# A change to a kernel

A Trainium2 kernel in raw Bass. Each change is traced through the code before it is run; then its result is given, and at the end why.

## The inputs

From the reference program:

~~~python
D_MODEL = 1024
BATCH = 1
SEQ = 256
DEPTH = 2
PLE_DIM = 256
N_HEADS = 16
HEAD_DIM = 64
ATT_DIM = N_HEADS * HEAD_DIM
NSA_KV_HEADS = 4
NSA_KV_DIM = NSA_KV_HEADS * HEAD_DIM
CMP_BLOCK = 32
CMP_STRIDE = 16
CMP_HIDDEN = 256
SEL_BLOCK = 64
SEL_TOPN = 16
WINDOW = 512
NSA_Q_BLOCK = 64
NSA_PROJ = ATT_DIM + 6 * NSA_KV_DIM + 3 * N_HEADS
MOBA_KV_HEADS = 4
MOBA_KV_DIM = MOBA_KV_HEADS * HEAD_DIM
MOBA_BLOCK = 256
MOBA_TOPK = 3
MOBA_Q_BLOCK = 16
N_GROUPS = 4
EXPERTS_PER_GROUP = 8
N_EXPERTS = N_GROUPS * EXPERTS_PER_GROUP
TOPK_IN_GROUP = 2
D_EXPERT = 128
NORM_EPS = 1e-6
FORCED_SCORE = 1e9
DEPTH_2 = 4
N_MIXERS = 3
N_SUB = 3
D_FF = 2816
MACARON_W = 0.5
N_A = (DEPTH_2 + 2) // 3
N_B = (DEPTH_2 + 1) // 3
N_C = DEPTH_2 // 3
N_A_VRES = max(N_A - 1, 0)
RW_HEAD = 64
RW_HEADS = D_MODEL // RW_HEAD
RW_DECAY_LORA = max(32, int(round(1.8 * D_MODEL ** 0.5 / 32)) * 32)
RW_AAA_LORA = max(32, int(round(1.8 * D_MODEL ** 0.5 / 32)) * 32)
RW_GN_EPS = 64e-5
MB_GROUPS = 8
def setup_inputs(seed=0):
    out = dict(first_inputs(seed))
    for name, value in second_inputs(seed + 1).items():
        if name != "x":
            out[name + "_2"] = value
    return out
def setup_inputs(seed=0):
    import zlib
    import numpy as np
    out = dict(_drawn_inputs(seed))
    spreads = {}
    factors = {'a_ck_pos': 3.877,
     'k_norm_shared': 2.956,
     'b_q_norm': 2.739,
     'moe_b_expert': 2.916,
     'rw_w1_2': 8.0,
     'rw_w2_2': 8.0,
     'rw_a0_2': 8.0,
     'rw_k_k_2': 4.356,
     'rw_k_a_2': 4.149,
     'rw_ln_w_2': 7.653,
     'rw_ln_b_2': 8.0,
     'rw_v0_2': 8.0,
     'rw_v1_2': 3.424,
     'rw_v2_2': 3.397,
     'mb_conv_b_2': 8.0,
     'mb_D_2': 5.038,
     'mb_norm_g_2': 5.744,
     'sw_q_norm_2': 8.0,
     'sw_k_norm_2': 8.0,
     'sw_sinks_2': 200.0}
    for name, (base, spread) in spreads.items():
        noise = np.random.default_rng([zlib.crc32(name.encode()), seed]).standard_normal(out[name].shape)
        drawn = base * np.exp(spread * noise) if base else spread * noise
        out[name] = jnp.asarray(drawn.astype(out[name].dtype))
    for name, factor in factors.items():
        out[name] = (out[name] * factor).astype(out[name].dtype)
    return out
~~~

## The kernel

This version passes the check below. Parts that the changes do not touch are left out, as marked.

~~~python
# ... lines 1 to 4 stand in the diff
from concourse.alu_op_type import AluOpType as ALU
F32 = mybir.dt.float32
FR = mybir.dt.float32r
I32 = mybir.dt.int32
ACT = mybir.ActivationFunctionType
AX = mybir.AxisListType
T = 256
D = 1024
KD = 8
SLOT = 3072
NSLOT = 4
PIECE = 1024
NPIECE = 8
# ... lines 18 to 24 left out
    cols, at = {}, 0
# ... lines 26 to 81 left out
        at = self.cols
# ... lines 83 to 86 left out
        at = self.size
# ... lines 88 to 92 left out
        for at, rows, cols, fn in self.params:
# ... lines 94 to 97 left out
        for at, rows, cols, fn in self.chunks:
# ... lines 99 to 148 left out
        self.sem, self.count, self.value, self.counted = sem, 0, {}, False
    def up(self, *events, by=1):
        self.count += by
        for event in events:
            self.value[event] = self.count
        return self.sem, by
# ... lines 155 to 160 left out
    def then_inc(self, sem, by):
        return self
# ... lines 163 to 165 left out
    def wait_ge(self, sem, value):
        if self.real is not None and value > self.seen.get(sem.name, 0):
            self.real.wait_ge(sem, value)
            self.seen[sem.name] = value
# ... lines 170 to 214 left out
        self.at, self.off, self.rows, self.cols, self.dst, self.freed = at, off, rows, cols, dst, []
class Piece:
    def __init__(self, at, raw, hi, lo, chunk, by, old, after):
        self.at, self.raw, self.hi, self.lo, self.chunk = at, raw, hi, lo, chunk
        self.by, self.old, self.after = by, old, after
# ... lines 220 to 226 left out
        self.ms, self.pieces, self.due = ms, pieces, due
class Lin:
    def __init__(self, st, name, kt, groups):
        self.st, self.name, self.kt, self.groups = st, name, kt, groups
# ... lines 231 to 233 left out
class Stage:
    pass
def build_program(nc, stop=None):
# ... lines 237 to 241 left out
    def sb(name, cols, dt=F32, rows=128):
        return ctx.enter_context(nc.sbuf_tensor(name, [rows, cols], dt))
    signals = []
    def signal(name):
        signals.append(Signal(ctx.enter_context(nc.semaphore(name))))
        return signals[-1]
    product, scored, turned, summed, small = (signal(n) for n in ("product", "scored", "turned", "summed", "small"))
    w_hi, x_hi, a_out, a_step = (signal(n) for n in ("w_hi", "x_hi", "a_out", "a_step"))
    w_lo_v, x_lo, v_out, x_new, v_ada, v_step = (
        signal(n) for n in ("w_lo_v", "x_lo", "v_out", "x_new", "v_ada", "v_step"))
    w_lo_g, g_step = signal("w_lo_g"), signal("g_step")
# ... lines 253 to 273 left out
    with ExitStack() as other:
        def sc(name, cols, dt):
            return other.enter_context(nc.sbuf_tensor(name, [128, cols], dt))
# ... lines 277 to 280 left out
        hx = sc("hx", 4096, FR)
    with ExitStack() as other:
        other.enter_context(nc.sbuf_tensor("below_hz", [128, 4096], F32))
# ... lines 284 to 298 left out
    in_hx = lambda k: (Hh[:, k, :], Hl[:, k, :])
# ... lines 300 to 332 left out
        at = len(chunks)
# ... lines 334 to 342 left out
    def piece(raw, c, slot, by, after):
        at = npieces[0]
        npieces[0] += 1
        n = 1
        for d in raw.shape[1:]:
            n *= d
        hi, lo = (wp[:, (2 * slot + j) * PIECE:(2 * slot + j) * PIECE + n] for j in range(2))
        if len(raw.shape) == 3:
            hi, lo = (a.rearrange("p (k n) -> p k n", k=raw.shape[1]) for a in (hi, lo))
        p = Piece(at, raw, hi, lo, c, by, slot_user.get(slot), after)
        slot_user[slot] = p
        c.freed += [({"v": w_lo_v, "g": w_lo_g}[who], ("piece", at)) for who in by]
        return p
    class Weights:
# ... lines 357 to 363 left out
        def one(self, raw, c):
            slot = self.slots[self.n % len(self.slots)]
            self.n += 1
            by = "g" if self.lead and self.n % 2 else "vg" if self.share else "v"
            return piece(raw, c, slot, by, self.after), slot
        def pieces(self, specs):
# ... lines 370 to 397 left out
        def take(self, n):
            early = []
            if len(self.ahead) < n:
                early = self.more(max(n, len(self.slots)) - len(self.ahead))
# ... lines 402 to 404 left out
        def lin(self, name):
            N, K, _ = self.specs[self.si]
            self.si += 1
            parts, groups, done = max(1, K // 1024), [], 0
            while done < N // 128:
                got, early = self.take(parts)
# ... lines 411 to 415 left out
        def tokens(self):
            got, early = self.take(self.specs[self.si][1] // 512)
# ... lines 418 to 420 left out
    def split_hi(e, pieces):
        for p in pieces:
            if p.after is not None:
                e.wait_ge(*p.after[0][p.after[1]])
            if p.old is not None:
                e.wait_ge(*product["used", p.old.at])
            e.wait_ge(*landed(p.chunk))
            e.act(p.hi, p.raw, ACT.Copy).then_inc(*w_hi.up(("piece", p.at)))
    def split_lo_v(e, pieces):
        for p in pieces:
            if "v" in p.by:
                e.wait_ge(*w_hi["piece", p.at])
                e.tt(p.share(p.lo, "v"), p.share(p.raw, "v"), p.share(p.hi, "v"), ALU.subtract).then_inc(
                    *w_lo_v.up(("piece", p.at)))
    def split_lo_g(e, pieces):
        for p in pieces:
            if "g" in p.by:
                e.wait_ge(*w_hi["piece", p.at])
                e.tt(p.share(p.lo, "g"), p.share(p.raw, "g"), p.share(p.hi, "g"), ALU.subtract).then_inc(
                    *w_lo_g.up(("piece", p.at)))
    def split_ready(e, p):
        e.wait_ge(*w_hi["piece", p.at])
        if "v" in p.by:
            e.wait_ge(*w_lo_v["piece", p.at])
        if "g" in p.by:
            e.wait_ge(*w_lo_g["piece", p.at])
    def mm3(e, out, w, x, start, stop):
        e.mm(out, w[0], x[0], start, False, skip=True)
        e.mm(out, w[0], x[1], False, False, skip=True)
        return e.mm(out, w[1], x[0], False, stop, skip=True)
    def lin_pe(e, lin, x, ready, freed, behind=lambda m: None):
        for g in lin.groups:
            for n, m in enumerate(g.ms):
# ... lines 454 to 456 left out
                for part, p in enumerate(g.pieces):
                    split_ready(e, p)
                    for k in range(kk):
                        c = part * kk + k
                        sig, event = ready(c)
# ... lines 462 to 468 left out
    def squares_dve(e, lin, dst, at=0):
# ... lines 470 to 474 left out
    def squares_act(e, lin, dst, sq3, at=0):
        for g in lin.groups:
            split_hi(e, g.due)
# ... lines 478 to 480 left out
    def only_split(split):
        def run(e, lin):
# ... lines 483 to 499 stand in the diff
                      ALU.add).then_inc(*x_new.up((lin.st, m), (lin.st, lin.name, m)))
# ... lines 501 to 511 left out
    def norm_act(e, st):
        for k in range(KD):
            e.wait_ge(*x_new[st - 1, k])
# ... lines 515 to 528 left out
        ps = bk.take(e, (st, "scale"), (v_out, (st, "scale")))
# ... lines 530 to 604 left out
    def ada_dve(e, i):
        w = ada[i][2].dst.rearrange("p (k n) -> p k n", k=8)
        acc = [ada_acc[:, n * 384:(n + 1) * 384] for n in range(2)]
        for k in range(2, 8):
            if k < 4:
                e.wait_ge(*a_step["ada", i, k % 2])
            else:
                e.wait_ge(*v_ada["part", i, k - 2])
            e.stt(acc[k % 2], w[:, k, :], cact[:, k:k + 1], acc[k % 2], ALU.mult, ALU.add).then_inc(
                *v_ada.up(("part", i, k), ("read", i)))
        e.wait_ge(*v_ada["part", i, 7])
        e.tt(acc[0], acc[0], acc[1], ALU.add).then_inc(*v_ada.up(("acc", i)))
    def ada_pe(e, i):
        ps = bk.take(e, ("ada", i), (v_ada, ("mods", i)))
# ... lines 619 to 621 left out
        ins.then_inc(*summed.up(("ada", i)))
    def ada_mods_dve(e, i):
        l, c, _ = ada[i]
# ... lines 625 to 644 stand in the diff
                fetch(("v", "vg", "g"))
            if u % 2 and pend is not None:
                g.summed[u], pend = pend, None
            if u >= first and u != first and u + 1 < units or first == u == 0:
                fetch(("v", "vg", "g"))
            if u % 2 == 0 and u >= first:
                pend = g.ada[u] = plan_ada()
            if first == u > 0:
                fetch(("v", "vg", "g"))
        assert len(g.pieces) == units
        return g
# ... lines 656 to 658 left out
    def part(halves, c):
        return [a[:, c:c + 128] for a in halves]
    def glu_pe(e, g, ready, hooks=(), cw=None):
        st = g.st
        bk.use([4, 5, 6, 7])
# ... lines 664 to 669 stand in the diff
                    for sig, event in ready(k):
                        e.wait_ge(*sig[event])
                    ins = mm3(e, ps[:, b * T:(b + 1) * T], part((p.hi, p.lo), k * 128), in_hx(k), k == 0, k == KD - 1)
                ins.then_inc(*product.up(("used", p.at), *([key] if b else [])))
        def spread(u):
# ... lines 675 to 677 left out
            e.mm(ps[:, 0:T], row_spread(u, 32), cw, True, True).then_inc(*summed.up(key))
        def down(u):
            p = g.pieces[u][2]
            split_ready(e, p)
            e.wait_ge(*x_lo[st, "hid", u])
# ... lines 683 to 704 left out
    def glu_act(e, g, hooks=(), cw=False):
        st = g.st
# ... lines 707 to 721 left out
        for u in range(g.units):
            if u < len(hooks):
# ... lines 724 to 729 stand in the diff
                for n in range(0 if u == g.first else u, u + 1):
                    hidden(n)
            if u == g.first > 0:
                split_hi(e, g.pieces[u + 1])
    def glu_dve(e, g, finish, hooks=(), cw=False):
        st = g.st
        def hidden(u):
            n = u % 3
            ps = bank(st, "glu", u)
            if cw:
# ... lines 740 to 748 left out
                e.wait_ge(*summed[st, "cw", u])
# ... lines 750 to 754 left out
            e.tt(el[n], sg[n], eh[n], ALU.subtract).then_inc(*x_lo.up((st, "hid", u)))
        for u in range(g.units):
            if u < len(hooks):
# ... lines 758 to 763 stand in the diff
                for n in range(0 if u == g.first else u, u + 1):
                    hidden(n)
            if u == g.first > 0:
                split_lo_v(e, g.pieces[u + 1])
            if u in g.summed:
                ada_mods_dve(e, g.summed[u])
        for m in range(8):
            e.wait_ge(*product[st, "down", g.units - 1, m | 1])
            finish(m, pb[m // 2][:, (m % 2) * T:(m % 2 + 1) * T])
# ... lines 773 to 778 stand in the diff
            sig, event = ready(k)
            e.wait_ge(*sig[event])
            ins = e.mm(ps[base:base + 16, 0:n], half_select(k), sq3[:, k, :], k == 0, k == count - 1)
        ins.then_inc(*summed.up((key, "sum")))
    def head_var_dve(e, key, base, n, mult, add, op1=ALU.add):
        e.wait_ge(*summed[key, "sum"])
        e.wait_ge(*v_step.last)
        ps = bank(key, "sum")[base:base + 16, 0:n]
# ... lines 787 to 790 left out
    def head_spread_pe(e, key, k, rows, base, n, root, freed):
        ps = bk.take(e, (key, "spread", k), freed)
        e.wait_ge(*v_step[root])
        e.mm(ps[:, 0:n], half_spread(k, base), rows, True, True).then_inc(*summed.up((key, "spread", k)))
# ... lines 795 to 798 left out
    class Unit:
        def __init__(self, h, q, k, bias, v, sink=None, gate=None, first=True, last=True, extra=(), q_key=None, k_key=None,
                     ready=()):
# ... lines 802 to 871 left out
    def attention_dve(e, st, units, off, bias_ready=None):
        for i in range(len(units) + 5):
# ... lines 874 to 906 left out
            if m is not None:
                e.wait_ge(*x_hi[st, "o", m])
                e.tt(Hl[:, m, :], bank(st, "o", m)[:, 0:T], Hh[:, m, :], ALU.subtract).then_inc(*x_lo.up((st, "o", m)))
    def alibi_pool(e, st, bias):
        e.wait_ge(*x_new[st - 1, 7])
        for h in range(16):
            e.ts(bias[h], C("dist"), -SLOPES[HEADS[h]], None, ALU.mult).then_inc(*g_step.up((st, "bias")))
    def copied_act(e, lin, dst):
        for g in lin.groups:
            split_hi(e, g.due)
# ... lines 917 to 929 stand in the diff
        dup = lambda a: (lambda I, n0, n1: dup_heads(W(a, a + 256)(I))[:, n0:n1])
        cut = lambda a: (lambda I, n0, n1: W(a + n0, a + n1)(I))
        w = Weights(st, (5, 6, 7), (x_new, (st - 1, 7)), (512, D, dup(1024)), (512, D, dup(1280)), (256, D, cut(1536)),
                    (256, D, cut(2048)), (D, D, lambda I, n0, n1: head_cols(W(0, 1024)(I))[:, n0:n1]))
# ... lines 934 to 946 left out
        l_out = w_out.lin("out")
# ... lines 948 to 961 left out
        units = []
        for h in range(16):
            g, r = HEADS[h] // 4, slice(64 * (h % 2), 64 * (h % 2) + 64)
            for b, (name, v_) in enumerate(vv):
                units.append(Unit(
# ... lines 967 to 971 left out
                    ready=[(a_out, (st, name, 1)), (v_out, (st, "pc", 1, 3))]))
# ... lines 973 to 1114 left out
        def act(e):
# ... lines 1116 to 1132 left out
            for qb in range(2):
                if qb == 0:
                    tokens_act(e, "vW", vW, 256, ACT.Copy)
                e.wait_ge(*v_step[st, "cdiff", qb])
# ... lines 1137 to 1154 stand in the diff
                        ahead=early, later=(x_lo, (st, "o", 7)))
        l_out = w_out.lin("out")
        qT, kT, vv = v3(wk, 0, 8, T), v3(wk, 2048, 2, T), v3(wk, 2560, 2, T)
        ksq = vv
        units = []
        for h in range(16):
            g, r = HEADS[h] // 4, slice(64 * (h % 2), 64 * (h % 2) + 64)
            units.append(Unit(h, qT[r, h // 2, :], kT[r, g // 2, :], bias(h),
                              lambda kb, g=g: vv[:, kb, g * 64:(g + 1) * 64], sink=sinks(h) if sinks else None,
                              q_key=((st, "q"), "unit", h // 2), k_key=((st, "k"), "unit", g // 2),
                              ready=[(a_out, (st, "v", 1))]))
# ... lines 1166 to 1199 left out
        def act(e):
            squares_act(e, l_k, kT, ksq)
            squares_act(e, l_q, qT, Q3)
            for tb in range(2):
                e.wait_ge(*product[st, "v", tb])
                if tb == 0:
                    e.wait_ge(*summed[(st, "k"), "sum"])
# ... lines 1207 to 1218 stand in the diff
        S = stage(st)
        offs = [3072, 3456] + [8192 + h * 384 for h in range(14)]
        bias = [wk[:, o:o + 384] for o in offs]
        A = grouped(st, (6, 7), lambda I: np.asarray(I["w_kv_shared"]), lambda I: np.asarray(I["b_w_q"])[0], in_hx, "kv",
                    in_hz, "q", 8192 + 14 * 384, lambda I: np.asarray(I["b_w_out"])[0], (7, 6, 5, 4, 3, 2), 1,
                    ("b_q", "k_shared"), lambda h: bias[h], None, (st, "bias"))
        def pe(e):
# ... lines 1226 to 1232 stand in the diff
            scaled_dve(e, st, "q", Zl, lambda k: pc("ln_mix1", k))
# ... lines 1234 to 1246 stand in the diff
    def swa(st, l):
        S = stage(st)
        W = lambda a, b: (lambda I: np.asarray(I["sw_w_qkv_2"])[0][:, a:b])
        A = grouped(st, range(3, 8), W(1024, 1536), W(0, 1024), in_hx, "h", in_hx, "h", 3072,
                    lambda I: np.asarray(I["sw_w_o_2"])[0], range(3, 8), 3, ("sw_q", "sw_k"), lambda h: C("swa"),
                    lambda h: pc("sinks", h), None)
        def pe(e):
# ... lines 1254 to 1260 stand in the diff
            adaln_dve(e, st, l, 1, True)
# ... lines 1262 to 1282 stand in the diff
            o += n
# ... lines 1284 to 1298 left out
        ready = lambda k: [(x_lo, (st, "h", k))]
# ... lines 1300 to 1371 left out
        def dve(e):
# ... lines 1373 to 1377 left out
            def norm_and_logits():
# ... lines 1379 to 1384 left out
                e.wait_ge(*summed[st, "lg"])
# ... lines 1386 to 1396 left out
            def finish(m, ps):
# ... lines 1398 to 1408 stand in the diff
                split_hi(e, G_.pieces[2])
                for name, a in (("ge", ge), ("e2", e2)):
                    e.wait_ge(*v_step[st, name])
# ... lines 1412 to 1431 stand in the diff
        def dve(e):
            adaln_gains_dve(e, st, l, s)
            norm_sums_dve(e, st)
            norm_dve(e, st)
            adaln_dve(e, st, l, s, True)
            e.ts(gs[:, 8:16], mods[:, l * 72 + s * 24 + 16:l * 72 + s * 24 + 24], 0.5, None, ALU.mult).then_inc(
                *v_step.up((st, "half")))
            def finish(m, ps):
                e.wait_ge(*v_step[st, "half"])
                e.stt(X3[:, m, :], ps, gs[:, 8 + m:9 + m], X3[:, m, :], ALU.mult, ALU.add).then_inc(*x_new.up((st, m)))
# ... lines 1442 to 1460 stand in the diff
            lin_pe(e, l_gate, in_hx, lambda c: (x_lo, (st, "h", c)), a_out)
# ... lines 1462 to 1474 stand in the diff
                    e.tt(Q3[:, m, :], Q3[:, m, :], bank(st, "proj", m)[:, 0:T], ALU.mult).then_inc(
                        *v_out.up((st, "proj", m)))
# ... lines 1477 to 1483 stand in the diff
            for g in l_gate.groups:
                split_hi(e, g.due)
# ... lines 1486 to 1506 stand in the diff
                        later=(summed, (st, "squares")))
        l_out = w_out.lin("out")
# ... lines 1509 to 1518 left out
        dst = lambda c: xsT[:, c, :] if c < 16 else (BT if c < 24 else CT)[:, c % 8, :]
        yh, yl = (lambda m: (Hh, Zh)[m // 8][:, m % 8, :]), (lambda m: (Hl, Zl)[m // 8][:, m % 8, :])
        ready = lambda c: (x_lo, (st, "h", c))
# ... lines 1522 to 1572 left out
        def pe(e):
# ... lines 1574 to 1595 left out
            for h in range(34):
# ... lines 1597 to 1618 left out
                for m in ([(h - 5) // 2] if h >= 5 and h % 2 else []) + ([15] if h == 33 else []):
# ... lines 1620 to 1623 left out
                    if m == 15:
                        ins.then_inc(*summed.up((st, "squares")))
            bk.use(range(8))
            for g in range(8):
                ps = bk.take(e, (st, "root", g), (v_out, (st, "root", g)))
                e.wait_ge(*v_step[st, "group root"])
                e.mm(ps[:, 0:T], row_spread(g, 8), hr[0:8, :], True, True).then_inc(*summed.up((st, "root", g)))
            lin_pe(e, l_out, lambda m: (yh(m), yl(m)), low_ready, x_new)
# ... lines 1632 to 1638 stand in the diff
            adaln_dve(e, st, l, 1, True)
# ... lines 1640 to 1698 left out
            def low(m):
                if m % 2 == 0:
                    e.wait_ge(*x_hi[st, "o", m])
                    e.tt(yl(m), xsT[:, m, :], yh(m), ALU.subtract).then_inc(*x_lo.up((st, "o", m)))
            for g in range(8):
                e.wait_ge(*summed[st, "root", g])
# ... lines 1705 to 1710 left out
            gated_dve(e, l_out, l)
        def act(e):
# ... lines 1713 to 1719 stand in the diff
            def silu(c):
                e.wait_ge(*v_step[st, "conv", c])
                e.act(dst(c), acc[c % 3], ACT.Silu).then_inc(*a_step.up((st, "silu", c)))
            for g in l_conv.groups:
                split_hi(e, g.due)
# ... lines 1725 to 1741 left out
            for h in range(34):
# ... lines 1743 to 1745 left out
                if h >= 2 and h % 2:
                    m = (h - 2) // 2
                    e.wait_ge(*g_step[st, "y", m])
                    e.act(zT[:, m, :], xsT[:, m, :], ACT.Square).then_inc(*a_step.up((st, "y2", m)))
            e.wait_ge(*summed[st, "squares"])
# ... lines 1751 to 1759 stand in the diff
            for m in range(16):
                e.wait_ge(*v_out[st, "y", m])
                e.wait_ge(*a_out[st, "z", m])
                e.tt(xsT[:, m, :], xsT[:, m, :], zT[:, m, :], ALU.mult).then_inc(*g_step.up((st, "y", m)))
# ... lines 1764 to 1770 stand in the diff
        KAPPA = float(np.exp(-0.5))
        offs = {n: i * 2048 for i, n in enumerate(("r", "k", "v", "kk", "a", "lw", "c"))}
        fl = {n: wk[:, a:a + 2048] for n, a in offs.items()}
        r3, k3, v3_, kk3, a3, lw3, c3 = (v3(wk, offs[n], 8, T) for n in ("r", "k", "v", "kk", "a", "lw", "c"))
        lo = v3(wk, 14336, 2, T)
# ... lines 1776 to 1778 left out
        ksq, xg = v3(wk, 19392, 8, T), v3(wk, 21440, 8, T)
# ... lines 1780 to 1788 stand in the diff
            return np.concatenate([ktiles(I_(f"rw_{n}1_2", i)(I)) for n, i in ranks], 1)
# ... lines 1790 to 1803 left out
        l_out = w_out.lin("out")
# ... lines 1805 to 1834 left out
        def pe(e):
# ... lines 1836 to 1840 left out
            def lora_in(name, at, rank, src, ready):
                w3 = first_of(at, rank)
                for n, a in enumerate(range(0, rank, 128)):
# ... lines 1844 to 1846 left out
                    for k in range(8):
                        sig, event = ready(k)
# ... lines 1849 to 1905 left out
        def split_mix_act(e, m, hi):
            for k in range(9):
                if k < 8:
                    e.wait_ge(*v_step[st, "mix", m, k])
                    if m == 3:
                        e.wait_ge(*product[st, "r", 7])
# ... lines 1912 to 1918 stand in the diff
            adaln_dve(e, st, l, 1, False)
# ... lines 1920 to 1974 left out
            e.wait_ge(*g_step[st, "tile", 7])
# ... lines 1976 to 1979 left out
            for k in range(9):
                if k < 8:
                    e.wait_ge(*summed[(st, "y"), "spread", k])
                    e.wait_ge(*g_step[st, "yg", k])
                    e.stt(y3[:, k, :], y3[:, k, :], pc(f"ln_w{j}", k), bank((st, "y"), "spread", k)[:, 0:T], ALU.mult,
                          ALU.mult).then_inc(*v_out.up((st, "yn", k)))
                if k:
                    e.wait_ge(*x_hi[st, "o", k - 1])
                    e.tt(Hl[:, k - 1, :], y3[:, k - 1, :], Hh[:, k - 1, :], ALU.subtract).then_inc(
# ... lines 1989 to 1995 stand in the diff
                pass
            for lin, dst, mix in ((l_r, r3, split_mix_act(e, 2, Ah)), (l_k, k3, split_mix_act(e, 3, Hh))):
                for g in lin.groups:
                    split_hi(e, g.due)
# ... lines 2000 to 2026 left out
            for m in range(8):
# ... lines 2028 to 2031 left out
                if m >= 2:
                    e.wait_ge(*v_step[st, "tile", m - 2])
                    e.wait_ge(*g_step[st, "tile", m - 2])
                e.act(e2, c3[:, m, :], ACT.Exp, scale=-KAPPA).then_inc(*a_step.up((st, "e2", m)))
                e.act(e3, c3[:, m, :], ACT.Exp, scale=KAPPA).then_inc(*a_step.up((st, "e3", m)))
                e.wait_ge(*g_step[st, "cut", m])
                e.act(e1, lw3[:, m, :], ACT.Exp, scale=-KAPPA).then_inc(*a_step.up((st, "e1", m)))
            e.wait_ge(*g_step[st, "tile", 7])
            e.wait_ge(*v_step[st, "tile", 7])
            interleaved(lambda m, n, mem: pair_act(e, m, n, mem))
            split_hi(e, w_out.first)
# ... lines 2043 to 2051 stand in the diff
            due_lo_g(e, l_r)
            due_lo_g(e, l_k)
            due_lo_g(e, l_v)
            if j:
                for m in range(8):
                    e.wait_ge(*v_step[st, "diff", m])
                    e.tt(v3_[:, m, :], v3_[:, m, :], diff3[:, m, :], ALU.add).then_inc(*g_step.up((st, "v", m)))
            for k in range(8):
                e3 = ex3[k % 2][:, 2, :]
                e.wait_ge(*v_step[st, "cum", k])
                e.tt(lw3[:, k, :], c3[:, k, :], lw3[:, k, :], ALU.subtract).then_inc(*g_step.up((st, "cut", k)))
# ... lines 2063 to 2066 left out
                e.tt(k3[:, k, :], k3[:, k, :], e3, ALU.mult).then_inc(*g_step.up((st, "tile", k)))
            interleaved(lambda m, n, mem: pair_pool(e, m, n, mem))
            split_lo_g(e, w_out.first)
            for k in range(8):
# ... lines 2071 to 2077 stand in the diff
            fm = lambda x3: (lambda u: x3[64 * uns[u][0]:64 * uns[u][0] + 64, m, uns[u][1] * 128:(uns[u][1] + 1) * 128])
            at_, bt_, kt_, rt_ = fm(kk3), fm(a3), fm(k3), fm(r3)
# ... lines 2080 to 2337 left out
        def pair_pool(e, m, n, mem):
# ... lines 2339 to 2342 left out
            e.tt(v3_[:, m, :], v3_[:, m, :], gate3[:, m, :], ALU.mult).then_inc(*g_step.up((st, "yb", m)))
            e.wait_ge(*a_step[st, "y2", m])
# ... lines 2345 to 2367 stand in the diff
    d_w = nc.dram_tensor("weights", [L.size], F32, kind="ExternalInput").ap()
    d_o = nc.dram_tensor("xT_out", [128, 2048], F32, kind="ExternalOutput").ap()
    def tensor_program(e):
        e.wait_ge(s_in, 48)
        for s in stages:
# ... lines 2373 to 2412 left out
        s.counted, s.count = True, 0
# ... lines 2414 to 2443 left out
~~~

## The check

Each version is built for the chip and then run in the instruction-level simulator with its race detector on. The run must end, and the outputs must be finite and agree with the reference within bounds. A version can fail by a data race, a semaphore race, a deadlock, NaN or inf, wrong values, a read of memory that it has not written, or a refusal by the build. The simulator fills memory that was never written with NaN and refuses most reads of bytes that still belong to an earlier tile.

## Change 1, to the kernel above

~~~diff
--- before.py
+++ after.py
@@ -1,4 +1,5 @@
 from contextlib import ExitStack
+import itertools
 import numpy as np
 import concourse.bass as bass
 import concourse.mybir as mybir
@@ -483,17 +484,23 @@
             for g in lin.groups:
                 split(e, g.due)
         return run
+    def last_hi(e, lin):
+        due_hi(e, lin)
+        split_hi(e, early(lin.st + 1))
+    def last_lo_g(e, lin):
+        due_lo_g(e, lin)
+        split_lo_g(e, early(lin.st + 1))
     due_hi, due_lo_v, due_lo_g = only_split(split_hi), only_split(split_lo_v), only_split(split_lo_g)
     def residual_dve(e, lin):
         for g in lin.groups:
-            split_lo_v(e, g.due)
+            split_lo_v(e, g.due if g is not lin.groups[-1] else early(lin.st + 1))
             for m in g.ms:
                 e.wait_ge(*product[lin.st, lin.name, m])
                 e.tt(X3[:, m, :], X3[:, m, :], bank(lin.st, lin.name, m)[:, 0:T], ALU.add).then_inc(
                     *x_new.up((lin.st, m), (lin.st, lin.name, m)))
     def gated_dve(e, lin, l):
         for g in lin.groups:
-            split_lo_v(e, g.due)
+            split_lo_v(e, g.due if g is not lin.groups[-1] else early(lin.st + 1))
             for m in g.ms:
                 e.wait_ge(*product[lin.st, lin.name, m])
                 e.stt(X3[:, m, :], bank(lin.st, lin.name, m)[:, 0:T], mod(l, 1, 2, m), X3[:, m, :], ALU.mult,
@@ -625,20 +632,26 @@
         e.wait_ge(*summed["ada", i])
         e.tt(mods[:, l * 72 + c * 3:l * 72 + c * 3 + 3], bank("ada", i)[:, 0:3], pc(f"ada_b{l}", c * 3, 3),
              ALU.add).then_inc(*v_ada.up(("mods", i)))
-    units_seen = [0]
-    def plan_glu(st, units, first, unit):
+    stages = []
+    def early(st):
+        return stages[st].first if st < len(stages) else []
+    def stage(st):
+        s = Stage()
+        s.st = st
+        assert st == len(stages)
+        stages.append(s)
+        return s
+    def plan_glu(st, units, first, unit, slot0, after):
         g = Stage()
         g.st, g.units, g.first, g.pieces, g.ada, g.summed = st, units, first, [], {}, {}
+        slot = itertools.count(slot0)
         def fetch(bys):
             u = len(g.pieces)
             c = chunk(128, 3072, lambda I: unit(I, u))
             g.pieces.append([])
             for j, by in enumerate(bys):
-                n = units_seen[0]
-                units_seen[0] += 1
-                g.pieces[u].append(piece(c.dst[:, j * PIECE:(j + 1) * PIECE], c, n % NPIECE, by,
-                                         (x_new, (st - 1, 7))))
-        fetch(("g", "g", "g"))
+                g.pieces[u].append(piece(c.dst[:, j * PIECE:(j + 1) * PIECE], c, next(slot) % NPIECE, by, after))
+        fetch(("v", "vg", "g"))
         pend = None
         for u in range(units):
             if u < first:
@@ -664,6 +677,18 @@
         def products(u):
             key = (st, "glu", u)
             ps = bk.take(e, key, (v_out, key))
+            if u == 0:
+                pair = g.pieces[u][0:2]
+                for p in pair:
+                    split_ready(e, p)
+                for k in range(KD):
+                    for sig, event in ready(k):
+                        e.wait_ge(*sig[event])
+                    for b, p in enumerate(pair):
+                        ins = mm3(e, ps[:, b * T:(b + 1) * T], part((p.hi, p.lo), k * 128), in_hx(k), k == 0 == b,
+                                  k == KD - 1)
+                ins.then_inc(*product.up(("used", pair[0].at), ("used", pair[1].at), key))
+                return
             for b, p in enumerate(g.pieces[u][0:2]):
                 split_ready(e, p)
                 for k in range(KD):
@@ -724,6 +749,8 @@
                 hooks[u]()
             elif u + 1 < g.units and u != g.first or g.first == 0 == u:
                 split_hi(e, g.pieces[u + 1])
+            elif u + 1 == g.units:
+                split_hi(e, early(st + 1))
             if g.ada.get(u) is not None:
                 ada_act(e, g.ada[u], st)
             if u >= g.first:
@@ -758,6 +785,8 @@
                 hooks[u]()
             elif u + 1 < g.units and u != g.first or g.first == 0 == u:
                 split_lo_v(e, g.pieces[u + 1])
+            elif u + 1 == g.units:
+                split_lo_v(e, early(st + 1))
             if g.ada.get(u) is not None:
                 ada_dve(e, g.ada[u])
             if u >= g.first:
@@ -773,6 +802,7 @@
     def glu_pool(e, g):
         for u in range(1, g.units):
             split_lo_g(e, g.pieces[u])
+        split_lo_g(e, early(g.st + 1))
     def head_sums_pe(e, key, base, sq3, n, count, ready):
         ps = bk.take(e, (key, "sum"), (v_step, (key, "sum")))
         for k in range(count):
@@ -917,13 +947,6 @@
             for m in g.ms:
                 e.wait_ge(*product[lin.st, lin.name, m])
                 e.act(dst[:, m, :], bank(lin.st, lin.name, m)[:, 0:T], ACT.Copy).then_inc(*a_out.up((lin.st, lin.name, m)))
-    stages = []
-    def stage(st):
-        s = Stage()
-        s.st = st
-        assert st == len(stages)
-        stages.append(s)
-        return s
     def nsa(st):
         S = stage(st)
         W = lambda a, b: (lambda I: np.asarray(I["a_w_in"])[0][:, a:b])
@@ -1137,18 +1160,18 @@
                 e.act(cs, cs, ACT.Exp).then_inc(*a_step.up((st, "cexp", qb)))
             attention_act(e, st, units, a_off)
             split_hi(e, w_out.first)
-            due_hi(e, l_out)
+            last_hi(e, l_out)
         def pool(e):
             split_lo_g(e, w.first)
             alibi_pool(e, st, bias)
             for l in list(l_win.values()) + l_k + [l_q]:
                 due_lo_g(e, l)
             split_lo_g(e, w_out.first)
-            due_lo_g(e, l_out)
+            last_lo_g(e, l_out)
         S.pe, S.dve, S.act, S.pool = pe, dve, act, pool
     def grouped(st, slots_in, w_kv, w_q, x_kv, t_kv, x_q, t_q, a_off, w_o, slots_out, early, gains, bias, sinks, bias_ready):
         A = Stage()
-        w = Weights(st, slots_in, (x_new, (st - 1, 7)), (256, D, lambda I, n0, n1: w_kv(I)[:, n0:n1]),
+        w = Weights(st, slots_in, None, (256, D, lambda I, n0, n1: w_kv(I)[:, n0:n1]),
                     (D, D, lambda I, n0, n1: head_cols(w_q(I))[:, n0:n1]), (None, D, lambda I: w_kv(I)[:, 256:512]))
         l_k, l_q, p_v = w.lin("k"), w.lin("q"), w.tokens()
         w_out = Weights(st, slots_out, (x_new, (st - 1, 7)), (D, D, lambda I, n0, n1: head_rows_of(w_o(I))[:, n0:n1]),
@@ -1207,12 +1230,13 @@
                 e.act(vv[:, tb, :], bank(st, "v", tb)[:, 0:256], ACT.Copy).then_inc(*a_out.up((st, "v", tb)))
             split_hi(e, w_out.first)
             attention_act(e, st, units, a_off)
-            due_hi(e, l_out)
+            last_hi(e, l_out)
         def pool(e):
             due_lo_g(e, l_k)
             due_lo_g(e, l_q)
             split_lo_g(e, w_out.first)
-            due_lo_g(e, l_out)
+            last_lo_g(e, l_out)
+        stages[st].first = w.first
         A.w, A.l_out, A.pe, A.dve, A.act, A.pool = w, l_out, pe, dve, act, pool
         return A
     def moba(st):
@@ -1226,7 +1250,6 @@
             norm_pe(e, st)
             A.pe(e)
         def dve(e):
-            split_lo_v(e, A.w.first)
             norm_sums_dve(e, st)
             norm_dve(e, st)
             scaled_dve(e, st, "kv", Hl, lambda k: pc("kv_norm", k))
@@ -1234,13 +1257,11 @@
             A.dve(e)
             residual_dve(e, A.l_out)
         def act(e):
-            split_hi(e, A.w.first)
             norm_act(e, st)
             scaled_act(e, st, "kv", Hh)
             scaled_act(e, st, "q", Zh)
             A.act(e)
         def pool(e):
-            split_lo_g(e, A.w.first)
             alibi_pool(e, st, bias)
             A.pool(e)
         S.pe, S.dve, S.act, S.pool = pe, dve, act, pool
@@ -1254,7 +1275,6 @@
             norm_pe(e, st)
             A.pe(e)
         def dve(e):
-            split_lo_v(e, A.w.first)
             adaln_gains_dve(e, st, l, 1)
             norm_sums_dve(e, st)
             norm_dve(e, st)
@@ -1262,21 +1282,20 @@
             A.dve(e)
             gated_dve(e, A.l_out, l)
         def act(e):
-            split_hi(e, A.w.first)
             norm_act(e, st)
             adaln_act(e, st, l, 1, Hh)
             A.act(e)
         def pool(e):
-            split_lo_g(e, A.w.first)
             A.pool(e)
         S.pe, S.dve, S.act, S.pool = pe, dve, act, pool
-    def moe(st, l):
+    def moe(st, l, slot0, after):
         S = stage(st)
         def unit(I, u):
             a = ktiles(np.asarray(I["moe_w_gate"])[l, u])
             b = ktiles(np.asarray(I["moe_w_up"])[l, u])
             return np.concatenate([a, b, np.asarray(I["moe_w_down"])[l, u]], 1)
-        G_ = plan_glu(st, 32, 2, unit)
+        G_ = plan_glu(st, 32, 2, unit, slot0, after)
+        S.first = G_.pieces[0]
         o = 0
         def take(n):
             nonlocal o
@@ -1398,11 +1417,9 @@
                 e.tt(X3[:, m, :], X3[:, m, :], ps, ALU.add).then_inc(*x_new.up((st, m)))
             glu_dve(e, G_, finish, (norm_and_logits, logits_by_token, weights_by_expert), True)
         def act(e):
-            split_hi(e, G_.pieces[0][0:2])
             for k in range(KD):
                 e.wait_ge(*x_new[st - 1, k])
                 e.act(Hh[:, k, :], X3[:, k, :], ACT.Copy, scale=gain(k)).then_inc(*x_hi.up((st, "h", k)))
-            split_hi(e, G_.pieces[0][2:3])
             def norm_and_logits():
                 split_hi(e, G_.pieces[1])
             def logits_by_token():
@@ -1412,20 +1429,19 @@
                     e.act(a, a, ACT.Exp).then_inc(*a_step.up((st, name)))
             glu_act(e, G_, (norm_and_logits, logits_by_token, lambda: None), True)
         def pool(e):
-            split_lo_g(e, G_.pieces[0][0:2])
             for k in range(KD):
                 e.wait_ge(*x_new[st - 1, k])
                 e.tt(Q3[:, k, :], X3[:, k, :], X3[:, k, :], ALU.mult).then_inc(*g_step.up((st, "square", k)))
-            split_lo_g(e, G_.pieces[0][2:3])
             glu_pool(e, G_)
         S.pe, S.dve, S.act, S.pool = pe, dve, act, pool
-    def ffn(st, l, s, w):
+    def ffn(st, l, s, w, slot0, after=None):
         S = stage(st)
         def unit(I, u):
             wi, wo = np.asarray(I["ffn_w_in_2"])[l, w], np.asarray(I["ffn_w_out_2"])[l, w]
             return np.concatenate([ktiles(wi[:, u * 128:(u + 1) * 128]),
                                    ktiles(wi[:, 2816 + u * 128:2816 + (u + 1) * 128]), wo[u * 128:(u + 1) * 128]], 1)
-        G_ = plan_glu(st, 22, 0, unit)
+        G_ = plan_glu(st, 22, 0, unit, slot0, after)
+        S.first = G_.pieces[0]
         def pe(e):
             norm_pe(e, st)
             glu_pe(e, G_, lambda k: [(x_lo, (st, "h", k))])
@@ -1442,19 +1458,18 @@
             glu_dve(e, G_, finish)
         def act(e):
             norm_act(e, st)
-            split_hi(e, G_.pieces[0])
             adaln_act(e, st, l, s, Hh)
             glu_act(e, G_)
         def pool(e):
-            split_lo_g(e, G_.pieces[0])
             glu_pool(e, G_)
         S.pe, S.dve, S.act, S.pool = pe, dve, act, pool
     def ple(st, l):
         S = stage(st)
         pT = pc(f"p{l}", 0, 512)
         ph, pl = ex[:, 0:512], ex[:, 512:1024]
-        w = Weights(st, range(8), (x_new, (st - 1, 7)), (D, D, lambda I, n0, n1: np.asarray(I["ple_w_gate"])[l][:, n0:n1]),
+        w = Weights(st, range(8), None, (D, D, lambda I, n0, n1: np.asarray(I["ple_w_gate"])[l][:, n0:n1]),
                     (D, 256, lambda I, n0, n1: np.asarray(I["ple_w_proj"])[l][:, n0:n1]), ahead=4)
+        S.first = w.first
         l_gate, l_proj = w.lin("gate"), w.lin("proj")
         def pe(e):
             norm_pe(e, st)
@@ -1462,13 +1477,12 @@
             lin_pe(e, l_proj, lambda k: (ph[:, k * T:(k + 1) * T], pl[:, k * T:(k + 1) * T]),
                    lambda c: (g_step, (st, "p")), v_out)
         def dve(e):
-            split_lo_v(e, w.first)
             norm_sums_dve(e, st)
             norm_dve(e, st)
             scaled_dve(e, st, "h", Hl, lambda k: pc(f"ln_ple{l}", k))
             due_lo_v(e, l_gate)
             for g in l_proj.groups:
-                split_lo_v(e, g.due)
+                split_lo_v(e, g.due if g is not l_proj.groups[-1] else early(st + 1))
                 for m in g.ms:
                     e.wait_ge(*product[st, "proj", m])
                     e.wait_ge(*a_out[st, "gate", m])
@@ -1477,7 +1491,6 @@
                     e.wait_ge(*v_out[st, "proj", m])
                     e.tt(X3[:, m, :], X3[:, m, :], Q3[:, m, :], ALU.add).then_inc(*x_new.up((st, m)))
         def act(e):
-            split_hi(e, w.first)
             norm_act(e, st)
             scaled_act(e, st, "h", Hh)
             e.act(ph, pT, ACT.Copy).then_inc(*x_hi.up((st, "p")))
@@ -1486,21 +1499,21 @@
                 for m in g.ms:
                     e.wait_ge(*product[st, "gate", m])
                     e.act(Q3[:, m, :], bank(st, "gate", m)[:, 0:T], ACT.Sigmoid).then_inc(*a_out.up((st, "gate", m)))
-            due_hi(e, l_proj)
+            last_hi(e, l_proj)
         def pool(e):
-            split_lo_g(e, w.first)
             e.wait_ge(*x_hi[st, "p"])
             e.tt(pl, pT, ph, ALU.subtract).then_inc(*g_step.up((st, "p")))
             due_lo_g(e, l_gate)
-            due_lo_g(e, l_proj)
+            last_lo_g(e, l_proj)
         S.pe, S.dve, S.act, S.pool = pe, dve, act, pool
     def mamba(st, l):
         S = stage(st)
         W = lambda a, b: (lambda I: np.asarray(I["mb_w_in_2"])[0][:, a:b])
         c_dt = raw_chunk(128, 256, lambda I: ktiles(W(6144, 6176)(I)), (v_step, (st, "dt weights")))
-        w = Weights(st, [4, 5, 6, 7] * 8 + [4, 5] * 8, (x_new, (st - 1, 7)),
+        w = Weights(st, [4, 5, 6, 7] * 8 + [4, 5] * 8, None,
                     (4096, D, lambda I, n0, n1: W(2048 + n0, 2048 + n1)(I)), (2048, D, lambda I, n0, n1: W(n0, n1)(I)),
                     ahead=3, share=True)
+        S.first = w.first
         l_conv, l_z = w.lin("conv"), w.lin("z")
         w_out = Weights(st, (4, 5, 6, 7), (x_new, (st - 1, 7)),
                         (D, 2048, lambda I, n0, n1: np.asarray(I["mb_w_out_2"])[0][:, n0:n1]), ahead=2,
@@ -1632,7 +1645,6 @@
         def dve(e):
             e.wait_ge(*x_hi[st, "dt weights"])
             e.tt(w_dt[1], c_dt.dst, w_dt[0], ALU.subtract).then_inc(*v_step.up((st, "dt weights")))
-            split_lo_v(e, w.first)
             adaln_gains_dve(e, st, l, 1)
             norm_sums_dve(e, st)
             norm_dve(e, st)
@@ -1713,7 +1725,6 @@
             e.wait_ge(*x_new[st - 1, 7])
             e.wait_ge(*landed(c_dt))
             e.act(w_dt[0], c_dt.dst, ACT.Copy).then_inc(*x_hi.up((st, "dt weights")))
-            split_hi(e, w.first)
             norm_act(e, st)
             adaln_act(e, st, l, 1, Hh)
             steps = softplus_act(e)
@@ -1751,9 +1762,8 @@
             for m in range(16):
                 e.wait_ge(*v_out[st, "yn", m])
                 e.act(yh(m), xsT[:, m, :], ACT.Copy).then_inc(*x_hi.up((st, "o", m)))
-            due_hi(e, l_out)
+            last_hi(e, l_out)
         def pool(e):
-            split_lo_g(e, w.first)
             due_lo_g(e, l_conv)
             due_lo_g(e, l_z)
             split_lo_g(e, w_out.first)
@@ -1764,7 +1774,7 @@
             for m in range(1, 16, 2):
                 e.wait_ge(*x_hi[st, "o", m])
                 e.tt(yl(m), xsT[:, m, :], yh(m), ALU.subtract).then_inc(*g_step.up((st, "o", m)))
-            due_lo_g(e, l_out)
+            last_lo_g(e, l_out)
         S.pe, S.dve, S.act, S.pool = pe, dve, act, pool
     def rwkv(st, l, j):
         S = stage(st)
@@ -1780,9 +1790,10 @@
         ex3 = [v3(wk, spare + i * 768, 3, T) for i in range(2)]
         kn = bsum[:, :]
         I_ = lambda name, n=j: (lambda I: np.asarray(I[name])[n])
-        w = Weights(st, [6, 7, 0, 1] * 2 + [6, 7, 1, 6, 7, 1, 6, 7] + [6, 7] * 4, (x_new, (st - 1, 7)),
+        w = Weights(st, [6, 7, 0, 1] * 2 + [6, 7, 1, 6, 7, 1, 6, 7] + [6, 7] * 4, None,
                     *[(D, D, lambda I, n0, n1, n=n: np.asarray(I["rw_w_rkv_2"])[j, n][:, n0:n1]) for n in range(3)],
                     ahead=3, share=True)
+        S.first = w.first
         l_r, l_k, l_v = w.lin("r"), w.lin("k"), w.lin("v")
         ranks = [("w", j), ("a", j), ("g", j)] + ([("v", 0)] if j else [])
         def first(I):
@@ -1912,7 +1923,6 @@
                     e.act(hi[:, k, :], Q3[:, k, :], ACT.Copy).then_inc(*x_hi.up((st, "mix", m, k)))
                 yield
         def dve(e):
-            split_lo_v(e, w.first)
             adaln_gains_dve(e, st, l, 1)
             norm_sums_dve(e, st)
             norm_dve(e, st)
@@ -1989,7 +1999,6 @@
                         *x_lo.up((st, "o", k - 1)))
             gated_dve(e, l_out, l)
         def act(e):
-            split_hi(e, w.first)
             norm_act(e, st)
             adaln_act(e, st, l, 1, H3)
             for _ in split_mix_act(e, 0, Hh):
@@ -2043,9 +2052,8 @@
             for k in range(8):
                 e.wait_ge(*g_step[st, "y", k])
                 e.act(Hh[:, k, :], y3[:, k, :], ACT.Copy).then_inc(*x_hi.up((st, "o", k)))
-            due_hi(e, l_out)
+            last_hi(e, l_out)
         def pool(e):
-            split_lo_g(e, w.first)
             for k in range(8):
                 e.wait_ge(*x_hi[st, "h", k])
                 e.tt(dx3[:, k, 1:T], H3[:, k, 0:T - 1], H3[:, k, 1:T], ALU.subtract).then_inc(*g_step.up((st, "dx", k)))
@@ -2071,7 +2079,7 @@
                 e.wait_ge(*v_out[st, "yn", k])
                 e.wait_ge(*g_step[st, "yb", k])
                 e.tt(y3[:, k, :], y3[:, k, :], v3_[:, k, :], ALU.add).then_inc(*g_step.up((st, "y", k)))
-            due_lo_g(e, l_out)
+            last_lo_g(e, l_out)
         def pair_pe(e, m, n, mem):
             mat = mem.mat
             of = lambda x: (lambda u: mat[x][:, u, :])
@@ -2345,23 +2353,23 @@
             e.tt(y3[:, m, :], y3[:, m, :], gate3[:, m, :], ALU.mult).then_inc(*g_step.up((st, "yg", m)))
         S.pe, S.dve, S.act, S.pool = pe, dve, act, pool
     nsa(0)
-    moe(1, 0)
+    moe(1, 0, 0, (x_lo, (0, "o", 7)))
     ple(2, 0)
     moba(3)
-    moe(4, 1)
+    moe(4, 1, 0, (x_lo, (3, "o", 7)))
     ple(5, 1)
-    ffn(6, 0, 0, 0)
+    ffn(6, 0, 0, 0, 3)
     rwkv(7, 0, 0)
-    ffn(8, 0, 2, 1)
-    ffn(9, 1, 0, 0)
+    ffn(8, 0, 2, 1, 0, (g_step, (7, "y", 7)))
+    ffn(9, 1, 0, 0, 2)
     mamba(10, 1)
-    ffn(11, 1, 2, 1)
-    ffn(12, 2, 0, 0)
+    ffn(11, 1, 2, 1, 3, (summed, (10, "squares")))
+    ffn(12, 2, 0, 0, 1)
     swa(13, 2)
-    ffn(14, 2, 2, 1)
-    ffn(15, 3, 0, 0)
+    ffn(14, 2, 2, 1, 1, (x_lo, (13, "o", 7)))
+    ffn(15, 3, 0, 0, 3)
     rwkv(16, 3, 1)
-    ffn(17, 3, 2, 1)
+    ffn(17, 3, 2, 1, 0, (g_step, (16, "y", 7)))
     d_x = nc.dram_tensor("xT_in", [128, 2048], F32, kind="ExternalInput").ap()
     d_p = nc.dram_tensor("params", [128, L.cols], F32, kind="ExternalInput").ap()
     d_c = nc.dram_tensor("consts", [128, NC], F32, kind="ExternalInput").ap()
~~~

### Trace

1. The diff, hunk by hunk.
 - `itertools` import.
 - `last_hi`, `last_lo_g`, and the last group of `residual_dve`/`gated_dve`: the next stage's first pieces are split at the end of the current stage. These touch `wp` slots, `w_hi`, `w_lo_v` and `w_lo_g`.
 - `early` and `stage` move up. `plan_glu` takes `slot0` and `after`, and unit 0 is shared as `("v","vg","g")`.
 - `products(0)`: the two halves of one PSUM bank are interleaved over k.
 - `glu_act`, `glu_dve` and `glu_pool`: early splits at the last unit.
 - nsa, grouped, mamba, rwkv: `last_*` calls; `after` becomes None for the input weights; `first` is recorded.
 - moba, swa, moe, ffn, ple, mamba, rwkv: the split of first pieces at stage start is removed.
 - Stage calls: `slot0` and `after` values.

2. `products(0)`. With T = 256, `ps[:, b * T:(b + 1) * T]` gives columns 0:256 and 256:512 of one 2 KiB bank. Does the second half start correctly? The start flag is `k == 0 == b`, true only for k=0, b=0. The Trainium skill's PSUM page says that a `first_mm` clears the bits of the whole bank, and that a later matmul without it overwrites where the bit is clear. At k=0, b=0 the bits clear and columns 0:256 are set. At k=0, b=1 columns 256:512 are clear, so the first matmul overwrites and the next two add. At k=3 and k=7 both halves add. No second `first_mm` falls inside the group. Closed by `k == 0 == b`. The increment covers both "used" events and the key after the last matmul, and matmuls complete in order, so it is late enough for all three.

3. Names. `grouped` has a parameter called `early`. Does it shadow the function? Its bodies call `last_hi` and `last_lo_g`, which take `early` from `build_program`. Closed. `early(18)` gives `[]` through `st < len(stages)`. The constructor that sets `Weights.first` is left out, so reading it before `lin` cannot be checked.

4. Deadlock in the glu stages. At u = units-1, ACT splits `early(st + 1)` before `hidden(u)`, and `down(u)` needs that hidden. Could an early piece's old user be the last down piece? For ffn its index is 65, in slot (slot0+65)%8 = slot0+1.
 - ffn6 (3): slot 4; rwkv begins 6,7,0.
 - ffn8 (0): slot 1; ffn9 begins 2,3,4.
 - ffn9 (2): slot 3; mamba begins 4,5,6.
 - ffn11 (3): slot 4; ffn12 begins 1,2,3.
 - ffn12 (1): slot 2; swa uses 3 to 7.
 - ffn14 (1): slot 2; ffn15 begins 3,4,5.
 - ffn15 (3): slot 4; rwkv16 begins 6,7,0.
 - moe: index 95, slot 7; ple begins 0 to 3.
No collision. The slot choice closes this.

5. Deadlock in the linear stages. In `residual_dve` the early low split stands before the last group's products. An old user in `w_out` needs only PE, whose bank for that product depends on events from before this projection. Nothing here makes PE wait for the later DVE adds. Whether the last group's `due` is always empty depends on lines left out.

6. Unit 0 low parts. `"v"` and `"vg"` now need DVE. `gated_dve`, `residual_dve`, ple's `dve` and `glu_dve` all call `split_lo_v` on `early`. The Pool share comes from `last_lo_g` or `glu_pool`. The writers exist before `split_ready`, apart from nsa's DVE call, which is left out.

7. Scratch under the early slots. moe(4) has `(x_lo, (3, "o", 7))`, which follows the attention outputs. For rwkv and mamba the addresses of `y3` and `xsT` are left out, so `(g_step, (7, "y", 7))` and `(summed, (10, "squares"))` cannot be judged.

8. Waits that left with the removed blocks. Each removed `split_hi` waited on `p.after`, formerly `(x_new, (st - 1, 7))`.
 - ffn, ple, moba, swa, mamba and rwkv: ACT runs `norm_act`, whose loop over all eight k waits `x_new[st - 1, k]`, before it writes Hh in `adaln_act`/`scaled_act` (Zh and `H3` included). Closed there.
 - Pool in ple waits `x_hi[st, "p"]`, which ACT issues after `norm_act`. Pool in rwkv waits `x_hi[st, "h", k]`. Closed.
 - ACT in moe has no `norm_act`. It must be traced alone.

9. ACT of moe(4). The old text was `split_hi(e, G_.pieces[0][0:2])`, whose pieces had `after` = `(x_new, (3, 7))`, followed by the Hh loop. The new text starts at once with `e.wait_ge(*x_new[st - 1, k])` and `e.act(Hh[:, k, :], X3[:, k, :], ACT.Copy, ...)`. For k=0 the wait is `x_new[3, 0]`. Who still reads Hh[:,0,:]? In stage 3, `attention_dve` builds `Hl[:, m, :]` from `bank(st, "o", m)` minus `Hh[:, m, :]`, so Hh/Hl hold the attention output as high and low halves. The output projection multiplies it: each product m contracts all eight k tiles. Its PE call itself is left out, but `(x_hi, (st,"o",m))` and `(x_lo, (st,"o",m))` are the only operands prepared for it.

10. Order by hand. PE issues products m=0..7, each reading Hh[:,0..7,:]. DVE adds m=0 and raises `x_new[3,0]` after product 0 alone. Product 7 reads Hh[:,0,:] later.

11. Could something else on ACT cover product 7? ACT first runs `last_hi`. The `w_out` slots are `(7, 6, 5, 4, 3, 2)`, and D×D gives 8 pieces: m=0..5 in slots 7,6,5,4,3,2, then m=6 in slot 7 and m=7 in slot 6. The due splits of pieces 6 and 7 wait for uses 0 and 1. The early pieces sit in slots 0,1,2 with `after` `(x_lo, (3,"o",7))`; slot 2 waits for use 5, and slots 0 and 1 have no `w_out` user. `landed` concerns the raw chunk ring, whose release for these pieces comes from low splits and not from products. The strongest product known is m=5. Nothing orders ACT behind products 6 and 7.

12. Then k=0: `x_new[3,0]` is already met, and ACT writes Hh[:,0,:] while PE may be reading it for m=6 or 7. For k=1..6, `x_new[3,k]` likewise says nothing of product 7; only k=7 is covered. The engines are independent streams with no semaphore path here. Early low splits on DVE before m=7 delay `x_new[3,7]` but do not hold ACT.

13. Pool in moe has the same loss of wait but writes `Q3` rather than Hh. By `x_new[3,0]` all attention outputs exist, so the q squares in `Q3` have been used. No fault seen. moe(1) after nsa has the same ACT pattern, with `w_out` slots left out; it may be the first to be met.

14. Weighing. The interleaved bank and the slot starts close. The unordered pair of PE read and ACT write on Hh does not, and it is missing on every schedule, so a race detector should report it before wrong values matter. The forecast is a data race at the entry to a moe stage.

Verdict before the run: it fails with a data race (chance of passing: 10 in 100).

### Result

The version failed with a data race.

~~~text
RaceCondition: Single-core race (core 0)
WRITE(hx) without proper synchronization with prior op READ(hx) which is PE instruction #1013, but this WRITE is only synchronized with PE instructions through #1010.
Prior Instruction I-3108 :  PE Matmult out=[dt.float32@pb3_set:[[512, 128], [1, 256]]] in=[dt.float32r@hx_set:[[4096, 128], [1, 256]], dt.float32r@wp_set+7168:[[16384, 128], [1, 128]]] start_tensor_calc=False stop_tensor_calc=False tile_size=(128, 128) tile_position=(0, 0) 
Current Instruction I-41932 : ACT Activation wait:S[x_new]>=9 out=[dt.float32r@hx_set:[[4096, 128], [1, 256]]] in=[dt.float32@xT_set:[[2048, 128], [1, 256]], 0, dt.float32@prm_set+8:[[2516, 128], [1, 1]], 0] func=ActivationFunctionType.Copy  update:S[x_hi]++1
~~~

## Trying a fix

Steps 9 to 12 found this. The unordered READ(hx) is PE #1013; the ACT write, with `S[x_new]>=9`, is ordered only through #1010. That write is the `Hh` copy for k=0, likely in `moe(1)`. ACT needs `x_new[st - 1, 7]` before its first copy.

~~~diff
--- before.py
+++ after.py
@@ -1418,6 +1418,6 @@
             glu_dve(e, G_, finish, (norm_and_logits, logits_by_token, weights_by_expert), True)
         def act(e):
+            e.wait_ge(*x_new[st - 1, 7])
             for k in range(KD):
-                e.wait_ge(*x_new[st - 1, k])
                 e.act(Hh[:, k, :], X3[:, k, :], ACT.Copy, scale=gain(k)).then_inc(*x_hi.up((st, "h", k)))
             def norm_and_logits():
~~~

DVE raises `x_new[st - 1, 7]` only after product 7, so every projection read of `Hh` precedes the copies, and the wait implies the lower seven. `last_hi` stands before it on ACT, so the splits that DVE and PE need are already issued and no cycle appears. The main risk is a second race hidden by this one, in the early slots over left-out scratch of rwkv or mamba. Chance of passing: 82 in 100.

The patched version passed the check.

The pass confirms that waiting for the last residual tile removes the reported race and that no other fault in this change stops the check; it was not run on a chip. The patch cures the fault: the early splits stay in the previous stage, and only the start of ACT's first seven copies before the last tile is given up, which the kernel before the change did not have either. Pool's `Q3` loop keeps its per-tile waits and passed with them.

## Why change 1 failed

The Trainium skill's architecture overview gives the rule: engines run in parallel and are ordered only by semaphores. Before the change `split_hi(e, G_.pieces[0][0:2])` stood first, and the `after` of its pieces, `(x_new, (st - 1, 7))`, also protected the copies behind it. A chip would be exposed to the same overwrite, and wrong sums could follow (not run).

The trace in hindsight. The forecast was right. Steps 8 to 12 decided it, and step 13 rightly named moe(1) as the possible first site: moe(1) and ple(2) alone raise `x_new` 16 times before moba(3) raises `x_new[3, 0]`, so the wait for that event in moe(4) would be for at least 17, and the message shows 9. Step 1 is false twice. It says "`early` and `stage` move up", but `early` is new and only `stages` and `stage` move. It also lists nsa under "`after` becomes None", but nsa's hunk changes only `last_hi` and `last_lo_g`. The slot sums of steps 4 and 11 recount correctly. Steps 3, 5, 6, 7, 9 and 13 left points to unprinted lines. The patched version's pass settles the interleaved bank, the slot starts and the rwkv and mamba `after` events for the simulator only.

To carry over. When a change moves a weight split out of a stage's start, list the waits it carried and check each later write on that engine against the earlier readers and writers of its buffer, and each later read against the writers. A per-tile wait on a projection's output does not cover a projection input that later tiles still read.
